# A change to a kernel

A Trainium2 kernel in raw Bass. Each change is traced through the code before it is run; then its result is given, and at the end why.

## The inputs

From the reference program:

~~~python
D_MODEL = 1024
BATCH = 1
SEQ = 256
DEPTH = 2
DEC_BATCH = 8
DEC_SEQ = 1
PAST_LEN = 2048
PAGE_SIZE = 128
N_EVEN = (DEPTH + 1) // 2
N_ODD = DEPTH // 2
MIX_A = D_MODEL // 2
MIX_B = D_MODEL - MIX_A
HG_HEAD_DIM = 128
HG_HEADS = MIX_A // HG_HEAD_DIM
GDN_HEAD_DIM = 128
GDN_HEADS = MIX_B // GDN_HEAD_DIM
GDN_CONV = 4
POOL_WINDOWS = (2, 4, 8, 16)
POOL_GROUPS = len(POOL_WINDOWS)
POOL_GROUP_DIM = D_MODEL // POOL_GROUPS
POOL_BUF = max(POOL_WINDOWS) - 1
D_FF = ((8 * D_MODEL // 3 + 127) // 128) * 128
IN_EVEN = 4 * MIX_A + 4 * MIX_B + 2 * GDN_HEADS
HG_CHUNK = 32
GDN_CHUNK = 64
EPS = 1e-6
kernel_name = 'hybrid_hgrn2_gdn_pool_decoder_step'
~~~

The reference program's inputs, by name, type and shape:

~~~text
x_prompt: float32 [1, 256, 1024]
x_sample: float32 [8, 1, 1024]
state_hgrn: float32 [1, 8, 4, 128, 128]
state_gdn: float32 [1, 8, 4, 128, 128]
state_gdn_conv: float32 [1, 8, 3, 1536]
state_pool: float32 [1, 8, 15, 1024]
hgrn_lb: float32 [1, 512]
w_in_even: float32 [1, 1024, 4104]
hgrn_norm_w: float32 [1, 128]
gdn_conv_w: float32 [1, 4, 1536]
gdn_a_log: float32 [1, 4]
gdn_dt_bias: float32 [1, 4]
gdn_norm_w: float32 [1, 128]
w_out_even: float32 [1, 1024, 1024]
pool_w_in: float32 [1, 1024, 1024]
pool_w_group: float32 [1, 4, 256, 256]
pool_scale: float32 [1, 1024]
norm_ffn1: float32 [2, 1024]
ffn1_w_gate: float32 [2, 1024, 2816]
ffn1_w_up: float32 [2, 1024, 2816]
ffn1_w_down: float32 [2, 2816, 1024]
norm_mix: float32 [2, 1024]
norm_ffn2: float32 [2, 1024]
ffn2_w_gate: float32 [2, 1024, 2816]
ffn2_w_up: float32 [2, 1024, 2816]
ffn2_w_down: float32 [2, 2816, 1024]
final_norm: float32 [1024]
~~~

## The kernel

This version passes the check below. Parts that the changes do not touch are left out, as marked.

~~~python
from contextlib import ExitStack
import numpy as np
import concourse.bass as bass
from concourse import mybir
F32 = mybir.dt.float32
F32R = mybir.dt.float32r
BF16 = mybir.dt.bfloat16
U16 = mybir.dt.uint16
ALU = mybir.AluOpType
ACT = mybir.ActivationFunctionType
P = 128
EPS = 1e-6
PROMPT, NSAMP = 256, 8
TOK = PROMPT + NSAMP
CH = PROMPT // P
D, DFF = 1024, 2816
KD, KF = D // P, DFF // P
BLK = 256
NB = DFF // BLK
HEADS, DH = 4, 128
MIX = D // 2
# ... lines 22 to 27 stand in the diff
LEVELS = 7
SLOT = 1024
ROW = 320
WARM = 12
RAW, SPL = 4, 4
LEAD = SPL - 1
READ = {2: 4, 4: 6, 5: 7}
GROUPS = (3, 2, 1, 0)
ORDER5 = (6, 7, 4, 5, 2, 3, 0, 1)
SUMB = (7, 5, 7, 7, 0, 0, 0)
POOLED = (7, 7, 8, 8, 7, 8, 6)
FFN_SLOTS = NB * 4 + KF
PROJ = [10, 11, 8, 9, 12, 13, 2, 3, 0, 1, 4, 5, 6, 7, 14, 15]
WO = [(0, 0), (1, 0), (0, 1), (1, 1), (2, 0), (2, 1), (3, 0), (3, 1)]
S_FFN = [0, FFN_SLOTS + 40, 2 * FFN_SLOTS + 40, 3 * FFN_SLOTS + 48]
S_PROJ = FFN_SLOTS
S_WOUT = S_PROJ + 32
S_PIN = 3 * FFN_SLOTS + 40
TOTAL = 4 * FFN_SLOTS + 48
assert S_PIN + 8 == S_FFN[3] and S_FFN[3] + FFN_SLOTS == TOTAL
C_NORM, C_SCALE, C_CONV, C_HGN, C_GDN, NPAR = 0, 56, 64, 112, 113, 114
def build(nc, A, O_):
    (state_hgrn, state_gdn, state_conv, state_pool, w_in, a_log, dt_bias, w_out, pool_in, pool_grp,
     f1g, f1u, f1d, f2g, f2u, f2d, x_t, params, conv_hist, pool_hist, w_ab) = A
    (y_prompt, y_sample, hg_p, gdn_p, conv_p, pool_p, hg_s, gdn_s, conv_s, pool_s) = O_
    FFN_W = [(f1g[0], f1u[0], f1d[0]), (f2g[0], f2u[0], f2d[0]),
             (f1g[1], f1u[1], f1d[1]), (f2g[1], f2u[1], f2d[1])]
    FFN_NORM = [0, 2, 3, 5]
    ctx = ExitStack()
    with ctx:
        def sb(name, shape, dt=F32, on=None):
            return (on or ctx).enter_context(nc.sbuf_tensor(name, shape, dt))
        def sem(name):
# ... lines 61 to 68 left out
        ident = sb("ident", [P, P])
        mean_w = sb("mean_w", [P, P])
        ones = sb("ones", [P, P])
        causal = sb("causal", [P, 2, P])
# ... lines 73 to 75 left out
        eps = sb("eps", [P, 1])
# ... lines 77 to 98 left out
        DEC = sb("DEC", [P, 8, P])
        AT = sb("AT", [P, 8, P])
        qscale = sb("qscale", [P, 1])
        headm = sb("headm", [96, HEADS])
# ... lines 103 to 124 left out
        QE = sb("QE", [P, 4, P])
# ... lines 126 to 146 left out
        RN = sb("RN", [P, TOK])
        part_sel = sb("part_sel", [P, 56])
        RN2 = sb("RN2", [P, TOK])
        KVH = sb("KVH", [P, 2, 32], F32R)
        KV3 = sb("KV3", [P, 2, 3, 32])
        KM = sb("KM", [96, HEADS, P], F32R)
# ... lines 153 to 155 left out
        SMALL = sb("SMALL", [P, 384])
# ... lines 157 to 159 left out
        ps = ctx.enter_context(nc.psum_tensor("ps", [P, 8, 512], F32))
        psA = ps[:, 4:6, :].rearrange("p b (i n) -> p (b i) n", n=P)
# ... lines 162 to 164 left out
        psX, psT, psV = [ps[:, b, :].rearrange("p (h n) -> p h n", n=P) for b in (4, 5, 6)]
# ... lines 166 to 175 left out
        def st(name):
            if name not in stage_sem:
                stage_sem[name] = sem(name)
            return stage_sem[name]
        PROW = VN[:, 0:2, :].rearrange("p i n -> p (i n)")[:, 0:KD * 23]
        block = ctx.enter_context(nc.Block())
        rstd2 = rstd[:, :].unsqueeze(1).broadcast_to([P, 2, TOK])
        def group_w(half):
            return (DEC, AT)[half][:, :, :].rearrange("p a b -> p (a b)").rearrange("p (a n) -> p a n", n=256)
# ... lines 185 to 206 left out
        def span(c):
            return slice(2 * P - 1, P - 1, -1) if c else slice(0, P)
        def tiles(a, l, side):
            return a.rearrange("p h (j two r) -> p h j two r", two=2, r=1 << l)[:, :, :, side, :]
        turned = [(slice(0, P), slice(0, P)), (slice(P, PROMPT), span(1)), (slice(PROMPT, TOK), slice(PROMPT, TOK))]
        def conv_acc(c):
            return (DEC, AT, VN)[c // 4][:, :, :].rearrange("p a b -> p (a b)")[:, c % 4 * PROMPT:(c % 4 + 1) * PROMPT]
        def conv_sums(g, c):
            return (DEC, AT, VN)[g][:, :, :].rearrange("p a b -> p (a b)").rearrange("p (k t) -> p k t", k=4)[:, :, span(c)]
        def both(a, step, l, mixed=False):
# ... lines 217 to 240 left out
        def _(sp):
# ... lines 242 to 280 left out
            for n, b in enumerate(PROJ):
                for half in range(2):
                    load(S_PROJ + 2 * n + half, half_block(w_in[0], b, half))
            for q, (n, half) in enumerate(WO):
# ... lines 285 to 297 left out
        def even_scalar(act, tick, link, norm, root):
            A = nc.scalar
            def slots(lo, hi):
                for q in range(lo, hi):
                    tick(S_PROJ + q)
            def tap0(c0):
                act.wait_ge(p_ready, c0 // 2 + 2 if c0 == 8 else (2 if c0 == 4 else 4))
                for c in range(c0, c0 + 4):
                    w = C_CONV + (CONV - 1) * CT + c
                    ins = A.activation(conv_acc(c), PT[:, 16 + c, 0:PROMPT], ACT.Identity, scale=par[:, w:w + 1])
                ins.then_inc(st("tap0"), 1)
            slots(0, 2)
            root(1)
            slots(2, 6)
            tap0(4)
            slots(6, 7)
            act.wait_ge(st("gate_rows"), 1)
            A.activation(GB[:, 6, :], GB[:, 7, :], ACT.Sigmoid).then_inc(st("gate_act"), 1)
            link(A.activation(GB[:, 1, :], GB[:, 0, :], ACT.Abs))
            link(A.activation(GB[:, 3, :], GB[:, 1, :], ACT.Exp, scale=-1.0))
            slots(7, 8)
            A.activation(ab8[:, 2:3], ab8[:, 1:2], ACT.Exp)
            A.activation(GB[:, 4, :], GB[:, 3, :], ACT.Ln, bias=1.0).then_inc(st("gate_act"), 1)
            slots(8, 10)
            tap0(0)
            slots(10, 14)
            tap0(8)
            act.wait_ge(st("conv"), 1)
            for g in range(2):
                for c in range(CH):
                    A.activation(C[:, 4 * g:4 * g + 4, c * P:(c + 1) * P], conv_sums(g, c), ACT.Silu)
            A.activation(C[:, 0:8, PROMPT:TOK], C[:, 0:8, PROMPT:TOK], ACT.Silu).then_inc(st("conv_silu"), 1)
            slots(14, 15)
            act.wait_ge(st("tok_T"), 1)
            A.copy(SMALL[:, 0:32], ps[:, 6, 0:32]).then_inc(st("gb_tok"), 1)
            act.wait_ge(st("conv_silu"), 1)
            A.activation(hn[:, :, :], C[:, 0:8, :], ACT.Square).then_inc(st("norm_sq"), 1)
            slots(15, 16)
            act.wait_ge(st("gb_rows_mm"), 1)
# ... lines 337 to 352 stand in the diff
                A.activation(C[:, 8:12, c * P:(c + 1) * P], conv_sums(2, c), ACT.Silu)
            A.activation(C[:, 8:12, PROMPT:TOK], C[:, 8:12, PROMPT:TOK], ACT.Silu).then_inc(st("conv_silu"), 1)
            def decay_state(j):
                act.wait_ge(st(f"samp_in{j if j < 6 else j - 6}"), 16 if j < 6 else 32)
                h = j % 4
                for b in range(NSAMP):
                    col = SMALL[:, 96 + 8 * h + b:97 + 8 * h + b] if j < 4 else GG[:, h, PROMPT + b:PROMPT + b + 1]
                    ins = A.activation(SV(j)[:, b, :], SV(j)[:, b, :], ACT.Identity, scale=col)
                ins.then_inc(st("samp_dec"), 1)
            act.wait_ge(st("bs"), 1)
            for j in range(4):
                decay_state(j)
                slots(22 + j, 23 + j)
            act.wait_ge(p_ready, 10)
            act.wait_ge(st("conv"), 2)
            act.wait_ge(st("crow"), 1)
            qa, fa = PT[:, 0:4, :], PT[:, 4:8, :]
            qpv, ksv = [a.rearrange("p (c h t) -> p c h t", c=CH, h=4) for a in (QP, KS)]
            for to, tok in turned:
                ins = A.activation(GG[:, :, to], fa[:, :, tok], ACT.Sigmoid)
            ins.then_inc(st("hg_g"), 1)
            for c in range(CH):
                A.activation(ksv[:, c], fa[:, :, span(c)], ACT.Sigmoid, scale=-1.0)
            A.activation(SMALL[:, 192:224].rearrange("p (h b) -> p h b", h=4), fa[:, :, PROMPT:TOK],
                         ACT.Sigmoid, scale=-1.0)
            slots(26, 27)
            act.wait_ge(st("tiles_T"), 1)
            A.copy(VT[:, :, :], psB).then_inc(st("tiles_copied"), 1)
            slots(27, 28)
            for c in range(CH):
                A.activation(qpv[:, c], qa[:, :, span(c)], ACT.Silu)
            A.activation(SMALL[:, 224:256].rearrange("p (h b) -> p h b", h=4), qa[:, :, PROMPT:TOK],
# ... lines 385 to 387 left out
            A.copy(READS, ps[:, 6, :]).then_inc(st("read_rows"), 1)
# ... lines 389 to 391 left out
            A.copy(HVT, psD).then_inc(st("tiles_copied"), 1)
            act.wait_ge(st("samp_vn"), 1)
            A.copy(KVH[:, 0, :].rearrange("p (h b) -> p h b", h=4), C[:, 4:8, PROMPT:TOK])
            A.copy(KVH[:, 1, :], WV[:, 0, :]).then_inc(st("kv_hi"), 1)
            slots(31, 32)
            act.wait_ge(st("kv_T"), 1)
            for h in range(HEADS):
# ... lines 399 to 402 left out
            def read_rows(y):
                act.wait_ge(st("samp_read"), y + 2)
                A.copy(HREADS[y], ps[:, 7, 0:128]).then_inc(st("read_rows"), 1)
            act.wait_ge(st("hg_att"), 1)
            def pack(l):
                A.copy(KP.rearrange("p (j two r) -> p j two r", two=2, r=1 << l), both(KS[:, 0:512], 512 + (1 << l), l, True))\
                    .then_inc(st("hg_pack"), 1)
            pack(0)
            for l in range(1, LEVELS):
                if 1 < l < LEVELS - 1:
                    act.wait_ge(st("inv_tc"), l)
                    A.copy(TP.rearrange("p (j two r) -> p j two r", two=2, r=1 << l), both(TU[:, 0:4, :].rearrange("p i n -> p (i n)"), 512 + (1 << l), l, True))\
# ... lines 415 to 421 left out
                A.copy(X, psX).then_inc(st("inv_xc"), 1)
                if l > 1:
                    act.wait_ge(st("inv_u"), l - 1)
                    if l < LEVELS - 1:
                        ins = A.copy(UP, psV)
                    else:
                        A.copy(U[:, 0:4, :], psV)
                        ins = A.copy(U[:, 4:8, :], psT)
# ... lines 430 to 433 left out
                if l == 1:
                    act.wait_ge(st("kv3"), 1)
                    A.copy(KVH[:, 0, :], SMALL[:, 192:224])
                    A.copy(KVH[:, 1, :].rearrange("p (h b) -> p h b", h=4), PT[:, 8:12, PROMPT:TOK])\
# ... lines 438 to 452 left out
            A.copy(S1[:, :, :], psA[:, 0:4, :]).then_inc(st("s1"), 1)
            act.wait_ge(st("tiles_T"), 5)
            A.copy(HKT, psC).then_inc(st("tiles_copied"), 1)
            act.wait_ge(st("hs_mm"), 1)
            A.copy(HS1, ps[:, 2, :]).then_inc(st("hs1"), 1)
            A.activation(RN2[0:1, 0:1], eps[0:1, 0:1], ACT.Sqrt)
            act.wait_ge(st("ho_mm"), 1)
            act.wait_ge(st("norm_ss"), 1)
            A.activation(hn[:, 0:4, 0:PROMPT], psC.rearrange("p (h c) t -> p h (c t)", h=4), ACT.Square)
            act.wait_ge(st("so"), 2)
            A.activation(hn[:, 0:4, PROMPT:TOK], O[:, 0:4, PROMPT:TOK], ACT.Square).then_inc(st("norm_sq"), 1)
            act.wait_ge(st("norm_ss"), 2)
            act.wait_ge(st("qk_n"), 2)
            A.activation(RN[:, 0:HALF], ps[:, 2, 0:HALF], ACT.Sqrt, bias=eps[:, 0:1], scale=1.0 / DH).then_inc(st("norm_root"), 1)
            samples_stored(act, (4, 5))
            def round_o(tiles):
                for k in tiles:
                    act.wait_ge(st("o_norm"), k + 1)
                    A.copy(x_hi[:, k, :], O[:, k, :]).then_inc(st("o_hi"), 1)
            round_o(range(2))
            act.wait_ge(st("o_mm"), 1)
            for c in range(CH):
                A.activation(hn[:, 4:8, c * P:(c + 1) * P], psA[:, 4 * c:4 * c + 4, :], ACT.Square)
            A.activation(hn[:, 4:8, PROMPT:TOK], O[:, 4:8, PROMPT:TOK], ACT.Square).then_inc(st("norm_sq"), 1)
            round_o(range(2, 4))
            act.wait_ge(st("norm_ss"), 3)
            A.activation(RN2[:, 0:HALF], ps[:, 6, 0:HALF], ACT.Sqrt, bias=eps[:, 0:1], scale=1.0 / DH).then_inc(st("norm_root"), 1)
# ... lines 480 to 498 left out
        def _(act):
            chain = [0]
            def link(ins):
                chain[0] += 1
                ins.then_inc(act_chain, 1)
                act.wait_ge(act_chain, chain[0])
            def tick(s, i=None):
# ... lines 506 to 511 left out
                nc.scalar.copy(w_hi[:, w % SPL, :], raw[:, w % RAW, :]).then_inc(hi_done, 1)
# ... lines 513 to 520 left out
            def norm(n, tiles=range(KD)):
                if tiles[0] == 0:
                    nc.scalar.activation(seed[:, :], eps[:, 0:1], ACT.Sqrt)
# ... lines 524 to 532 left out
            def root(n):
                act.wait_ge(ss_done, n + 1)
                nc.scalar.activation(rstd[:, :], ps[:, sum_bank(n), 0:TOK], ACT.Sqrt, bias=eps[:, 0:1]).then_inc(root_done, 1)
            def ffn(n):
# ... lines 537 to 542 left out
                def round_a(b, i=None):
                    act.wait_ge(prod_done, v(b + 1, i, 2))
                    f = 2 * (b - b0) if i is None else i * 4 + 2 * (b - b0)
                    nc.scalar.copy(a_hi[:, bass.ds(f, 2), :], pr[:, :, :]).then_inc(ahi_done, 1)
# ... lines 547 to 589 left out
            nc.scalar.activation(seed[:, :], eps[:, 0:1], ACT.Identity)
# ... lines 591 to 594 left out
            def quarter(s, y):
                nc.scalar.copy(w_hi[:, s, y * BLK:(y + 1) * BLK], raw[:, s, y * BLK:(y + 1) * BLK])\
# ... lines 597 to 632 left out
            nc.scalar.activation(rinv[:, 0:2], ps[:, 0:2, 0], ACT.Sqrt, bias=eps[:, 0:1]).then_inc(root_done, 1)
            act.wait_ge(rstd_done, 7)
            for c in range(CH):
# ... lines 636 to 639 left out
            nc.scalar.activation(rsam[:, :], ps[:, 6, 0:NSAMP], ACT.Sqrt, bias=eps[:, 0:1]).then_inc(root_done, 1)
            act.wait_ge(st("y_ok1"), 2)
            act.dma_start(y_prompt[0, P:2 * P, 512:D], PTf[:, D + 512:2 * D]).then_inc(st("y_out"), 16)
        def even_vector(dve, tick, link, residual, weighted, root_inverse):
# ... lines 644 to 649 left out
            def slots(lo, hi):
                for q in range(lo, hi):
                    if q > 5:
                        evacuate(q // 2 - 1)
                    tick(S_PROJ + q)
            def tap(c0, j):
                back = CONV - 1 - j
                for c in range(c0, c0 + 4):
                    w = C_CONV + j * CT + c
                    acc = conv_acc(c)[:, back:PROMPT]
                    ins = V.scalar_tensor_tensor(acc, PT[:, 16 + c, 0:PROMPT - back], par[:, w:w + 1], acc, ALU.mult,
                                                 ALU.add)
                return ins
            def evac(n):
                dve.wait_ge(used, S_PROJ + 2 * n + 2)
                b, z = PROJ[n], proj_bank(n)
                for to, tok in turned if b in (4, 5) else [(slice(0, TOK), slice(0, TOK))]:
# ... lines 667 to 672 left out
            V.tensor_tensor(WAB[:, :, 0:8], WAB[:, :, 0:8], par[:, 8:16].unsqueeze(2).broadcast_to([P, KD, 8]), ALU.mult)\
# ... lines 674 to 677 left out
            V.tensor_tensor(RN2[:, :], ps[:, 7, 0:TOK], rstd[:, :], ALU.mult).then_inc(st("gb_parts"), 1)
# ... lines 679 to 686 left out
            V.tensor_scalar(GB[:, 0, :], GB[:, 7, :], ab8[:, 0:1], None, ALU.add).then_inc(st("gate_rows"), 1)
# ... lines 688 to 695 left out
            link(V.tensor_tensor(GB[:, 2, :], GB[:, 2, :], GB[:, 4, :], ALU.add))
# ... lines 697 to 708 left out
            def wall(j):
                return par[:, C_CONV + j * CT:C_CONV + (j + 1) * CT].unsqueeze(2).broadcast_to([P, CT, NSAMP])
            cs = C[:, :, PROMPT:TOK]
            hist = CB[:, :, :].rearrange("p c (b r) -> p c b r", r=CONV - 1)
            tmp = SMALL[:, 256:256 + CT * NSAMP].rearrange("p (c b) -> p c b", c=CT)
            link(V.tensor_tensor(cs, PT[:, 16:28, PROMPT:TOK], wall(CONV - 1), ALU.mult))
            for j in range(CONV - 1):
                link(V.tensor_tensor(tmp, hist[:, :, :, j], wall(j), ALU.mult))
                ins = V.tensor_tensor(cs, cs, tmp, ALU.add)
                if j < CONV - 2:
                    link(ins)
            ins.then_inc(st("conv"), 1)
            dve.wait_ge(st("conv"), 1)
            dve.wait_ge(st("gate_rows"), 2)
            dve.wait_ge(st("gate_act"), 1)
            for y in range(2):
                ins = V.tensor_tensor(SMALL[0:8, 256 + 32 * y:288 + 32 * y].rearrange("p (h b) -> p h b", h=4),
                                      GB[:, 5 + y, PROMPT:TOK].unsqueeze(1).broadcast_to([8, 4, NSAMP]),
                                      ident[0:8, 4 * y:4 * y + 4].unsqueeze(2).broadcast_to([8, 4, NSAMP]), ALU.mult)
            ins.then_inc(st("gate_rows"), 1)
            slots(13, 14)
            evacuate(6)
            dve.wait_ge(st("crow"), 1)
            slots(14, 15)
            dve.wait_ge(st("tap0"), 3)
            link(tap(8, 2))
            slots(15, 16)
            evacuate(7)
            link(tap(8, 1))
            tap(8, 0).then_inc(st("conv"), 1)
            dve.wait_ge(st("gb_tok"), 1)
            tokv = SMALL[:, 0:32].rearrange("p (c y j) -> p c y j", c=2, y=2)
            beta = SMALL[:, 56:64]
            V.tensor_copy(beta.rearrange("p (c h) -> p c h", c=2), tokv[:, :, 1, 4:8])
            link(V.tensor_scalar(SMALL[:, 72:80].rearrange("p (c h) -> p c h", c=2), tokv[:, :, 1, 4:8], -1.0,
                                 None, ALU.mult))
# ... lines 745 to 760 stand in the diff
                    .then_inc(st("qk_n"), 1)
                slots(19 + y, 20 + y)
            dve.wait_ge(st("dec_exp"), 1)
            V.tensor_copy(SMALL[:, 80:84], DEC[:, 0:4, P - 1])
            link(V.tensor_copy(SMALL[:, 84:88], DEC[:, 4:8, 0]))
            def by_chunk(a):
                return a[:, :, :].rearrange("p (c h) n -> p c h n", c=CH)
            def masks(a):
                return a[:, :, :].unsqueeze(2).broadcast_to([P, CH, 4, P])
            link(V.tensor_tensor(by_chunk(AT), by_chunk(DEC), masks(strict),
                                 ALU.mult))
            link(V.tensor_tensor(by_chunk(DEC), by_chunk(DEC), masks(causal),
                                 ALU.mult))
            slots(21, 24)
            dve.wait_ge(st("gram_mm"), 1)
            for i in range(8):
                ins = V.scalar_tensor_tensor(AT[:, i, :], psA[:, i, :], SMALL[:, 72 + i:73 + i], AT[:, i, :],
                                             ALU.mult, ALU.mult)
            link(ins)
            V.tensor_tensor(AT[:, 0:4, :], AT[:, 0:4, :], AT[:, 4:8, :], ALU.add).then_inc(st("gdn_in"), 1)
            slots(24, 25)
            dve.wait_ge(st("gram_mm"), 2)
            V.tensor_tensor(DEC[:, :, :], DEC[:, :, :], psB, ALU.mult).then_inc(st("gdn_in"), 1)
            slots(25, 26)
            dve.wait_ge(st("ebl"), 1)
            dve.wait_ge(st("qk_n"), 2)
            V.tensor_tensor(QE[:, :, :], QE[:, :, :], C[:, 0:4, P:2 * P], ALU.mult).then_inc(st("gdn_in"), 1)
            smp = slice(PROMPT, TOK)
            def hb(ap):
                return ap.rearrange("p (h b) -> p h b", h=4)
            vn, kq, tmp2 = WV[:, 0, :], WV[:, 1, :], WV[:, 2, :]
            V.tensor_tensor(hb(kq), C[:, 4:8, smp], C[:, 0:4, smp], ALU.mult).then_inc(st("samp_kq"), 1)
            dve.wait_ge(st("qk_zero"), 1)
            for bh in range(2):
                for y in range(2):
                    ins = V.tensor_copy(QK4[:, :, bh, :, 2 * bh + y],
                                        C[:, 4 * y:4 * y + 4, PROMPT + 4 * bh:PROMPT + 4 * bh + 4])
# ... lines 798 to 800 left out
            rdq = SMALL[:, 352:384]
            def hbb(ap):
                return ap.rearrange("p h (bh bl) -> p h bh bl", bh=2)
            def kv_parts(y, keys, values):
# ... lines 805 to 809 left out
                V.tensor_copy(k3[:, 0:2, :], hi[:, 0, :].unsqueeze(1).broadcast_to([P, 2, 32]))
                V.tensor_copy(v3[:, 0:3:2, :], hi[:, 1, :].unsqueeze(1).broadcast_to([P, 2, 32]))
                V.tensor_tensor(hb(k3[:, 2, :]), keys, hb(hi[:, 0, :]), ALU.subtract)
                V.tensor_tensor(hb(v3[:, 1, :]), values, hb(hi[:, 1, :]), ALU.subtract).then_inc(st("kv3"), 1)
            def kv_rows(y):
# ... lines 815 to 817 left out
                if y:
                    V.tensor_tensor(KM[:, :, :], ps[0:96, 7, 256:384].unsqueeze(1).broadcast_to([96, HEADS, P]),
                                    headm[:, :].unsqueeze(2).broadcast_to([96, HEADS, P]), ALU.mult)
                V.tensor_tensor(VM[:, :, :], ps[0:96, 7, 384:512].unsqueeze(1).broadcast_to([96, NSAMP, P]),
                                diagm[:, :].unsqueeze(2).broadcast_to([96, NSAMP, P]), ALU.mult)\
                    .then_inc(st("kv_rows"), 1)
            idb = ident[:, :].unsqueeze(1).broadcast_to([P, 8, P])
            def mask(m, n=4):
                return lvl[:, m, :].bitcast(U16).unsqueeze(1).broadcast_to([P, n, P])
            def halves(m, l, side, n=4):
                return half_cols(lvl[:, m, :].bitcast(U16), l, side).unsqueeze(1).broadcast_to([P, n, P >> (l + 1), 1 << l])
            def parts_of(bank, l):
                v = bank.rearrange("p h (c j r) -> p h c j r", c=CH, r=1 << l)
# ... lines 831 to 843 left out
            for side, m in ((0, LEVELS), (1, 0)):
                ins = V.copy_predicated(tiles(UP, 1, side), halves(m, 1, side), tiles(AT[:, 0:4, :], 1, side))
# ... lines 846 to 848 left out
            V.copy_predicated(T[:, 4:8, :], mask(LEVELS), psX)
            V.copy_predicated(T[:, 0:4, :], mask(0), psX).then_inc(st("inv_tc"), 1)
            slots(29, 30)
            dve.wait_ge(st("hg_in"), 1)
            link(V.tensor_scalar(SMALL[:, 224:256], SMALL[:, 224:256], DH ** -0.5, None, ALU.mult))
            V.tensor_tensor(WV[:, 3, :], SMALL[:, 192:224], SMALL[:, 224:256], ALU.mult).then_inc(st("samp_kq"), 1)
            link(V.tensor_scalar(QP, QP, DH ** -0.5, None, ALU.mult))
            V.tensor_tensor(*[a.rearrange("p (c h t) -> p c h t", c=CH, h=4) for a in (QG, QP)],
                            GG[:, :, 0:PROMPT].rearrange("p h (c t) -> p c h t", c=CH), ALU.mult).then_inc(st("hg_q"), 1)
            dve.wait_ge(st("qk_zero"), 2)
            hq = SMALL[:, 224:256].rearrange("p (y z bh bl) -> p y z bh bl", y=2, z=2, bh=2)
# ... lines 860 to 863 left out
            rdh = SMALL[:, 256:288].rearrange("p (y z bh bl) -> p y z bh bl", y=2, z=2, bh=2)
# ... lines 865 to 874 left out
            V.tensor_tensor(vn, tmp2, SMALL[:, 128:160], ALU.mult).then_inc(st("samp_vn"), 1)
# ... lines 876 to 881 left out
            def decay_state(j):
                dve.wait_ge(st(f"samp_in{j if j < 6 else j - 6}"), 16 if j < 6 else 32)
                V.tensor_tensor(SV(j), SV(j), GG[:, j - 4, PROMPT:TOK].unsqueeze(2).broadcast_to([P, NSAMP, P]), ALU.mult)\
                    .then_inc(st("dec5"), 1)
            def new_state(j):
# ... lines 887 to 891 left out
                V.tensor_tensor(SV(j), SV(j), psD, ALU.add).then_inc(st("samp_new"), 1)
            kv_rows(0)
            evacuate(15)
            for r in range(LEVELS + 1):
# ... lines 896 to 909 left out
                if r == LEVELS:
                    dve.wait_ge(st("tiles_T"), 4)
                    read_columns(1)
                    V.tensor_tensor(KT[:, :, :], psA, SMALL[:, 80:88].unsqueeze(2).broadcast_to([P, 8, P]), ALU.mult)\
                        .then_inc(st("kt"), 1)
                    dve.wait_ge(st("vn_mm"), 1)
                    V.tensor_tensor(VN[:, 0:4, :], psB[:, 0:4, :], beta[:, 0:4].unsqueeze(2).broadcast_to([P, 4, P]),
# ... lines 917 to 931 left out
                if r == 1:
                    kv_parts(1, hb(SMALL[:, 192:224]), PT[:, 8:12, smp])
# ... lines 934 to 944 left out
            V.tensor_tensor(O[:, 4:8, smp], hb(rdq), hb(WV[:, 2, :]), ALU.add).then_inc(st("so"), 1)
            V.tensor_tensor(O[:, 0:4, smp], hb(SMALL[:, 256:288]), hb(WV[:, 4, :]), ALU.add).then_inc(st("so"), 1)
            totc = total(LEVELS - 1)[:, 4:8].unsqueeze(2).broadcast_to([P, 4, P])
# ... lines 948 to 950 left out
            link(V.tensor_tensor(VN[:, 4:8, :], psA[:, 4:8, :],
                                 SMALL[:, 52:56].unsqueeze(2).broadcast_to([P, 4, P]), ALU.mult))
            V.tensor_tensor(VT[:, 4:8, :], VT[:, 4:8, :], VN[:, 4:8, :], ALU.subtract).then_inc(st("rhs1"), 1)
            dve.wait_ge(st("s1"), 1)
            V.tensor_tensor(S2[:, :, :], S1[:, :, :], SMALL[:, 68:72].unsqueeze(2).broadcast_to([P, 4, P]), ALU.mult)
# ... lines 956 to 960 left out
            V.tensor_tensor(VN[:, 4:8, :], psB[:, 0:4, :], beta[:, 4:8].unsqueeze(2).broadcast_to([P, 4, P]), ALU.mult)\
                .then_inc(st("vn"), 1)
            dve.wait_ge(st("hs_mm"), 2)
            V.tensor_tensor(HS2, HS2, ps[:, 3, :], ALU.add).then_inc(st("hs2"), 1)
# ... lines 965 to 968 left out
            V.tensor_tensor(O[:, 0:4, 0:PROMPT], psC.rearrange("p (h c) t -> p h (c t)", h=4),
                            PT[:, 12:16, 0:PROMPT], ALU.mult)
            V.tensor_tensor(O[:, 0:4, smp], O[:, 0:4, smp], PT[:, 12:16, smp], ALU.mult).then_inc(st("o_gated"), 1)
            def factors(y):
                f = (RN, RN2)[y][:, 0:HALF]
                dve.wait_ge(st("norm_root"), y + 2)
                V.reciprocal(f, f).then_inc(st("norm_r"), 1)
# ... lines 976 to 994 left out
            V.tensor_tensor(S2[:, :, :], S2[:, :, :], psB[:, 4:8, :], ALU.add).then_inc(st("s2"), 1)
            factors(1)
            dve.wait_ge(st("norm_sq"), 3)
            for c in range(CH):
                V.tensor_tensor(O[:, 4:8, c * P:(c + 1) * P], psA[:, 4 * c:4 * c + 4, :], PT[:, 28:32, c * P:(c + 1) * P],
# ... lines 1000 to 1023 left out
        def odd_vector(dve, tick, link, residual, root_inverse):
# ... lines 1025 to 1034 left out
            end = PAD + PROMPT
            for m, gi in enumerate(GROUPS):
                pair, w = slice(2 * gi, 2 * gi + 2), WINDOWS[gi]
# ... lines 1038 to 1043 left out
                u, us = up[:, pair, PAD:PAD + PROMPT], up[:, pair, PAD + PROMPT:]
                out = hn[:, pair, :]
                hs = SMALL[:, 64 + 16 * gi:80 + 16 * gi].rearrange("p (k b) -> p k b", k=2)
                if m == 0:
                    dve.wait_ge(st("hist_sums"), 1)
                if gi == 0:
                    V.memset(out[:, :, 0:1], 0.0)
                    V.tensor_tensor(out[:, :, 1:PROMPT], u[:, :, 0:PROMPT - 1], u[:, :, 1:PROMPT], ALU.subtract)
                    V.scalar_tensor_tensor(out[:, :, PROMPT:TOK], us, -1.0, hs, ALU.mult, ALU.add)\
# ... lines 1053 to 1055 left out
                for step in range(gi + 1):
                    back = 1 << step
                    lo = 2 * back - 1
                    link(V.tensor_tensor(dst[:, pair, lo:end], src[:, pair, lo:end], src[:, pair, lo - back:end - back],
                                         ALU.add))
                    src, dst = dst, (wb if dst is wa else wa)
                win = src[:, pair, PAD:PAD + PROMPT]
                first = V.tensor_tensor(win[:, :, 0:16], win[:, :, 0:16], cnt[:, gi, :].unsqueeze(1).broadcast_to([P, 2, 16]), ALU.mult)
                V.scalar_tensor_tensor(out[:, :, PROMPT:TOK], us, 1.0 / w - 1.0, hs, ALU.mult, ALU.add)
                link(first)
                V.scalar_tensor_tensor(out[:, :, 0:PROMPT], win, 1.0 / w, u, ALU.mult, ALU.subtract).then_inc(st("pool_d"), 1)
# ... lines 1067 to 1073 left out
        def _(dve):
            chain = [0]
            def link(ins):
                chain[0] += 1
                ins.then_inc(dve_chain, 1)
                dve.wait_ge(dve_chain, chain[0])
# ... lines 1080 to 1086 left out
            def residual(scale, ended, n=None, tiles=range(KD)):
                for z in tiles:
# ... lines 1089 to 1091 left out
                    nc.vector.scalar_tensor_tensor(x[:, d, :], ps[:, (z + 2) % 8 if n == 5 else d, 0:TOK], sc, x[:, d, :], ALU.mult, ALU.add)\
# ... lines 1093 to 1104 left out
            def root_inverse(n):
                dve.wait_ge(root_done, n + 1)
                nc.vector.reciprocal(rstd[:, :], rstd[:, :]).then_inc(rstd_done, 1)
# ... lines 1108 to 1167 left out
            def constants():
                dve.wait_ge(st("consts"), 1)
                link(nc.vector.tensor_tensor(fold[:, :], ident[:, 0:32], ident[:, 32:64], ALU.add))
                link(nc.vector.tensor_tensor(fold[:, :], fold[:, :], ident[:, 64:96], ALU.add))
                link(nc.vector.tensor_tensor(fold[:, :], fold[:, :], ident[:, 96:128], ALU.add))
                f3 = fold[0:96, :].rearrange("p (h b) -> p h b", h=4)
                nc.vector.tensor_tensor(headm[:, :], f3[:, :, 0], f3[:, :, 1], ALU.add)
                link(nc.vector.tensor_tensor(diagm[:, :], f3[:, 0, :], f3[:, 1, :], ALU.add))
                for b in range(2, NSAMP):
                    if b < 4:
                        nc.vector.tensor_tensor(diagm[:, :], diagm[:, :], f3[:, b, :], ALU.add)
                    ins = nc.vector.tensor_tensor(headm[:, :], headm[:, :], f3[:, :, b], ALU.add)
# ... lines 1180 to 1182 left out
                for gi, w in enumerate(WINDOWS):
# ... lines 1184 to 1188 left out
            nc.vector.memset(eps[:, :], EPS)
# ... lines 1190 to 1226 left out
            nc.vector.reciprocal(rinv[:, :], rinv[:, :]).then_inc(rstd_done, 1)
            dve.wait_ge(rstd_done, 7)
            for c in range(CH):
# ... lines 1230 to 1233 left out
            nc.vector.reciprocal(rsam[:, :], rsam[:, :]).then_inc(rstd_done, 1)
            dve.wait_ge(rstd_done, 8)
            dve.wait_ge(xwhi_done, 8 * 7)
            nc.vector.tensor_tensor(PTf[:, 2 * D:2 * D + KD * NSAMP].rearrange("p (k b) -> p k b", k=KD),
                                    XH[:, :].rearrange("p (k t) -> p k t", k=KD)[:, :, PROMPT:TOK],
                                    rsam[:, :].unsqueeze(1).broadcast_to([P, KD, NSAMP]), ALU.mult).then_inc(st("y_ok1"), 1)
        def even_tensor(pe, mm, three, blk_slot, first_slots, xw_slot):
            tr = nc.tensor.transpose
# ... lines 1242 to 1244 left out
            def slots(lo, hi):
                for q in range(lo, hi):
                    n = q // 2
                    if q == 30:
                        pe.wait_ge(st("inv_tc"), 1)
                    elif n >= 2 and q % 2 == 0:
                        pe.wait_ge(p_ready, n - 1)
                    blk_slot(S_PROJ + q, q % 2, proj_bank(n))
            ch = [(c, h) for c in range(2) for h in range(4)]
            hc = [(h, c) for h in range(4) for c in range(2)]
            pe.wait_ge(st("wab"), 1)
            for k in range(KD):
                j = 32 * (k % 4)
                ins = mm(ps[j:j + 32, 7, 0:TOK], WAB[:, k, :], x[:, k, :], start=k < 4, stop=k > 3)
            ins.then_inc(st("gb_mm"), 1)
            slots(4, 6)
            def rows_of(g):
                return part_sel[:, 24 - 8 * g:56 - 8 * g]
            pe.wait_ge(st("consts"), 2)
            pe.wait_ge(st("gb_parts"), 1)
            mm(ps[0:8, 7, 0:TOK], fold[:, 0:8], RN2[:, :], start=True, stop=True).then_inc(st("gb_mm"), 1)
            slots(6, 14)
            slots(14, 16)
            pe.wait_ge(st("gate_act"), 1)
            pe.wait_ge(st("gate_rows"), 2)
            for c in range(2):
                for y, row in ((0, 5), (1, 6)):
                    ins = tr(ps[:, 6, 16 * c + 8 * y:16 * c + 8 * y + 8], GB[:, row, c * P:(c + 1) * P], ident[0:8, 0:8])
            ins.then_inc(st("tok_T"), 1)
            pe.wait_ge(st("gate_rows"), 3)
            mm(ps[:, 7, 0:64], ones[0:8, :], SMALL[0:8, 256:320], start=True, stop=True).then_inc(st("gb_rows_mm"), 1)
            slots(16, 17)
            pe.wait_ge(st("gb_tok"), 1)
            gt = SMALL[:, 0:32].rearrange("p (c y j) -> p c y j", c=2, y=2)
# ... lines 1279 to 1286 stand in the diff
            pe.wait_ge(st("bs"), 1)
# ... lines 1288 to 1301 stand in the diff
                for h in range(4):
                    rows = slice(32 * h, 32 * h + 32)
                    for i in range(2):
                        one = 32 * h + 4 * t0 + 8 * i
                        ins = mm(ps[:, 4 + h, i * HALF:(i + 1) * HALF], ident[rows, one:one + 1].broadcast_to([32, P]),
                                 RN[rows, 0:HALF], start=True, stop=True)
                ins.then_inc(st("norm_bc"), 1)
                slots(20 + y, 21 + y)
            pe.wait_ge(st("qk_n"), 2)
            for i, (c, h) in enumerate(ch):
                kk = C[:, 4 + h, c * P:(c + 1) * P]
                ins = mm(psA[:, i, :], kk, kk, start=True, stop=True)
            ins.then_inc(st("gram_mm"), 1)
            for i, (c, h) in enumerate(ch):
                ins = mm(psB[:, i, :], C[:, 4 + h, c * P:(c + 1) * P], C[:, h, c * P:(c + 1) * P], start=True,
                         stop=True)
            ins.then_inc(st("gram_mm"), 1)
            slots(22, 26)
            pe.wait_ge(st("gdn_in"), 2)
            pe.wait_ge(st("conv_silu"), 2)
            for i, (c, h) in enumerate(ch):
                ins = tr(psB[:, i, :], C[:, 8 + h, c * P:(c + 1) * P], ident[:, :])
# ... lines 1324 to 1331 stand in the diff
                mm(ps[:, 7, 128 + 32 * y:160 + 32 * y], ones[:, :], WV[:, 1 + 2 * y, :], start=True, stop=True)\
                    .then_inc(st("samp_kq_mm"), 1)
            def kv_rows(y):
                pe.wait_ge(st("kv3"), y + 1)
                if y:
                    pe.wait_ge(st("kv_rows"), 1)
                for z in range(2):
                    ins = tr(ps[0:96, 7 if y or z else 6, 256 + 128 * z:384 + 128 * z], KV3[:, z].rearrange("p a b -> p (a b)"),
                             ident[:, :])
                ins.then_inc(st("kv_T"), 1)
            slots(27, 28)
            pe.wait_ge(st("tiles_copied"), 1)
            key_query(0)
            slots(28, 29)
            pe.wait_ge(st("samp_dec"), 4)
            pe.wait_ge(st("qk4"), 1)
            for h in range(4):
                for bh in range(2):
                    for bl in range(4):
                        ins = mm(ps[32 * bl:32 * bl + 4, 6, h * P:(h + 1) * P], QK4[:, h, bh, bl, :],
                                 SV(h)[:, 4 * bh + bl, :], start=bh == 0, stop=bh == 1)
            ins.then_inc(st("samp_read"), 1)
            slots(29, 30)
            pe.wait_ge(st("read_rows"), 1)
            for h in range(4):
                ins = tr(ps[:, 6, h * P:(h + 1) * P], READS[:, h * P:(h + 1) * P], ident[:, :])
            ins.then_inc(st("read_T"), 1)
            slots(30, 31)
            pe.wait_ge(p_ready, 15)
            for i, (h, c) in enumerate(hc):
                ins = tr(psD[:, i, :], PT[:, 8 + h, c * P:(c + 1) * P], ident[:, :])
            ins.then_inc(st("tiles_T"), 1)
            slots(31, 32)
            kv_rows(0)
            def read_back(y):
                pe.wait_ge(st("read_rows"), y + 2)
                tr(ps[:, 7, 256 + y * P:256 + (y + 1) * P], HREADS[y], ident[:, :]).then_inc(st("read_T"), 1)
            for r in range(LEVELS + 1):
# ... lines 1370 to 1372 left out
                if inverse:
                    pe.wait_ge(st("inv_tc"), r)
                    for h in range(4):
                        ins = mm(psX[:, h, :], AT[:, h, :], both(T[:, 4 + h, :], (1 << r) - 512, r), start=True, stop=True)
                    ins.then_inc(st("inv_x"), 1)
                if 2 <= r < LEVELS - 1:
                    pe.wait_ge(st("inv_pack"), r - 1)
                    for h in range(4):
                        ins = tr(psV[:, h, :], TP[:, h * P:(h + 1) * P], ident[:, :])
                    ins.then_inc(st("inv_u"), 1)
                if r == LEVELS - 1:
                    for c, bank in ((1, psV), (0, psT)):
                        for h in range(4):
                            ins = tr(bank[:, h, :], T[:, 4 * (1 - c) + h, :], ident[:, :])
                    ins.then_inc(st("inv_u"), 1)
                if r == LEVELS:
                    pe.wait_ge(st("inv"), LEVELS)
                    for i, (c, h) in enumerate(ch):
                        ins = tr(psA[:, i, :], C[:, 4 + h, c * P:(c + 1) * P], ident[:, :])
# ... lines 1392 to 1404 left out
                def attention(lo, hi):
                    for h in range(lo, hi):
                        one, two = slice(h * P, (h + 1) * P), slice((4 + h) * P, (5 + h) * P)
# ... lines 1408 to 1457 left out
            for h in range(4):
                ins = mm(psA[:, h, :], KT[:, h, :], VN[:, h, :], start=True, stop=True)
# ... lines 1460 to 1462 left out
            for i in range(8):
                ins = tr(psC[:, i, :], KS[:, (4 * (i % 2) + i // 2) * P:(4 * (i % 2) + i // 2 + 1) * P], ident[:, :])
            ins.then_inc(st("tiles_T"), 1)
            pe.wait_ge(st("s1"), 1)
            for h in range(4):
                ins = mm(psA[:, 4 + h, :], C[:, 4 + h, P:2 * P], S1[:, h, :], start=True, stop=True)
# ... lines 1469 to 1488 left out
            def mean_squares(y, bank):
                pe.wait_ge(st("norm_sq"), y + 2)
                for i in range(2):
                    for h in range(4):
                        ins = mm(ps[32 * h:32 * h + 32, bank, 0:HALF], rows_of(i),
                                 hn[:, 4 * y + h, i * HALF:(i + 1) * HALF], start=i == 0, stop=i == 1)
                ins.then_inc(st("norm_ss"), 1)
            def factors(y, f):
                pe.wait_ge(st("norm_r"), y + 2)
                for h in range(4):
                    rows = slice(32 * h, 32 * h + 32)
                    for i in range(2):
                        row = 32 * h + 8 * i
                        ins = mm(ps[:, 4 * y + h, i * HALF:(i + 1) * HALF], ident[rows, row:row + 1].broadcast_to([32, P]),
                                 f[rows, 0:HALF], start=True, stop=True)
# ... lines 1504 to 1506 left out
            for h in range(4):
                mm(psA[:, h, :], VN[:, h, :], DEC[:, h, :], start=True, stop=True)
            for h in range(4):
                if h == 1:
                    mean_squares(0, 2)
                mm(psA[:, 4 + h, :], S1[:, h, :], QE[:, h, ::-1], start=True, stop=False)
                ins = mm(psA[:, 4 + h, :], VN[:, 4 + h, :], DEC[:, 4 + h, ::-1], start=False, stop=True)
# ... lines 1514 to 1516 left out
            factors(0, RN[:, :])
# ... lines 1518 to 1521 left out
            for q, (n, half) in enumerate(WO):
# ... lines 1523 to 1526 left out
                for k4 in range(4):
# ... lines 1528 to 1530 left out
                    if (q, k4) == (1, 2):
                        pe.wait_ge(st("s2"), 1)
                        pe.wait_ge(st("o_gated"), 2)
                        factors(1, RN2[:, :])
# ... lines 1535 to 1539 left out
        def odd_tensor(pe, mm, three, first_slots, xw_slot):
            tr = nc.tensor.transpose
# ... lines 1542 to 1552 left out
            for m, g in enumerate(GROUPS):
# ... lines 1554 to 1560 left out
        def _(pe):
# ... lines 1562 to 1675 left out
            def back(c, tiles):
                for d in tiles:
                    ins = nc.tensor.transpose(ps[:, 2 + 2 * c + d // 4, d % 4 * P:(d % 4 + 1) * P],
                                              XH[:, d * TOK + c * P:d * TOK + (c + 1) * P], ident[:, :])
                return ins
            def token_sums(z):
                for c in range(CH):
# ... lines 1683 to 1698 left out
            for z in (6, 0, 7):
                ins = mm(ps[:, 6, 0:NSAMP], mean_w[:, :], hn[:, z, PROMPT:TOK], start=z == 6, stop=z == 7)
            ins.then_inc(ss_done, 1)
        @block.gpsimd
        def _(pool):
            G = nc.gpsimd
            n_chain = [0]
            def link(ins):
                n_chain[0] += 1
                ins.then_inc(pool_chain, 1)
                pool.wait_ge(pool_chain, n_chain[0])
            link(G.memset(ident[:, :], 0.0))
            G.affine_select(out=ident[:, :], in_=ident[:, :], compare_op=ALU.not_equal, fill=1.0, base=0,
# ... lines 1712 to 1718 left out
            def sum_squares(n):
                acc = hn[:, tile_of(n, 0), :]
                pool.wait_ge(sq_done, 8 * n + 1)
                for z in range(1, POOLED[n]):
                    pool.wait_ge(sq_done, 8 * n + z + 1)
                    ins = G.tensor_tensor(acc, acc, hn[:, tile_of(n, z), :], ALU.add)
# ... lines 1725 to 1728 left out
            G.memset(causal[:, :, :], 1.0)
            link(G.memset(strict[:, :, :], 1.0))
            for c, d in ((0, 1), (1, -1)):
                G.affine_select(out=causal[:, c, :], in_=causal[:, c, :], compare_op=ALU.is_ge, fill=0.0, base=0,
# ... lines 1733 to 1736 left out
            link(G.tensor_copy(lvl[:, 2 * LEVELS, :], ident[:, :]))
# ... lines 1738 to 1748 left out
            link(G.memset(qscale[:, :], 1.0))
            for h in range(4):
                ins = G.memset(qscale[32 * h:32 * h + 16, :], DH ** -0.5)
# ... lines 1752 to 1781 left out
            G.tensor_copy(CROW.rearrange("p (c r) -> p c r", c=CT), PT[:, 16:16 + CT, PROMPT - 3:TOK]).then_inc(st("crow"), 1)
# ... lines 1783 to 1785 left out
            for l in range(LEVELS):
                out = total(l)
                if l == 0:
                    gv = GG[:, :, 0:PROMPT].rearrange("p h (c j two) -> p c h j two", c=CH, two=2)
                    out, sides = out.rearrange("p (c h j) -> p c h j", c=CH, h=4), (gv[:, :, :, :, 0], gv[:, :, :, :, 1])
# ... lines 1791 to 1830 left out
            sums = SMALL[:, 64:128].rearrange("p (k b) -> p k b", k=KD)
            for gi, w in enumerate(WINDOWS):
                pair = slice(2 * gi, 2 * gi + 2)
                rows = [hist[:, pair, :, PBUF - 1 - t] for t in range(w - 1)]
                ins = G.tensor_copy(sums[:, pair, :], rows[0])
                for row in rows[1:]:
                    link(ins)
                    ins = G.tensor_tensor(sums[:, pair, :], sums[:, pair, :], row, ALU.add)
# ... lines 1839 to 1845 left out
            G.tensor_copy(PROW.rearrange("p (k r) -> p k r", k=KD), up[:, :, PAD + PROMPT - PBUF:PAD + TOK]).then_inc(st("prow"), 1)
# ... lines 1847 to 1855 left out
_OUTS = [(1, PROMPT, D), (P, KD * NSAMP), (1, 1, HEADS, DH, DH), (1, 1, HEADS, DH, DH), (P, CT * (CONV - 1 + NSAMP)),
         (P, KD * (PBUF + NSAMP)), (1, NSAMP, HEADS, DH, DH), (1, NSAMP, HEADS, DH, DH), (1, NSAMP, CONV - 2, 3 * MIX),
         (1, NSAMP, PBUF - 1, D)]
def slots(w):
    return w.reshape(len(w), 2, 4, P, -1, BLK).transpose(0, 4, 1, 3, 2, 5).reshape(len(w), -1, SLOT)
def padded(a):
    return np.pad(a, ((0, 0), (0, -a.shape[1] % 64)))
def layout(inputs):
# ... lines 1864 to 1871 left out
    rows = norms + [inputs["final_norm"], inputs["pool_scale"][0], inputs["gdn_conv_w"][0], inputs["hgrn_norm_w"],
                    inputs["gdn_norm_w"]]
    out["params"] = padded(np.concatenate([r.reshape(-1, P) for r in rows]).T)
# ... lines 1875 to 1878 left out
def gather(outs):
    outs[1] = rows_of(outs[1], KD)[:, None]
    conv, pooled = rows_of(outs[4], CT), rows_of(outs[5], KD)
# ... lines 1882 to 1885 left out
def rows_of(a, k):
    return a.reshape(P, k, -1).transpose(2, 1, 0).reshape(-1, k * P)
def kernel(**inputs):
# ... lines 1889 to 1891 left out
    arrays, ins, outs = {}, [], []
# ... lines 1893 to 1896 left out
    for i, shape in enumerate(_OUTS):
# ... lines 1898 to 1901 left out
~~~

## The check

Each version is built for the chip and then run in the instruction-level simulator with its race detector on. The run must end, and the outputs must be finite and agree with the reference within bounds. A version can fail by a data race, a semaphore race, a deadlock, NaN or inf, wrong values, a read of memory that it has not written, or a refusal by the build. The simulator fills memory that was never written with NaN and refuses most reads of bytes that still belong to an earlier tile. The race detector takes semaphore waits and drains, with what follows from them, as order. Queue order serves between TensorE's matmuls and transposes, except in the row-tile case below; on another engine it does not order a compute instruction's write after an earlier compute instruction's read, whatever the distance. It also counts as data races, when nothing orders them, two engines on one PSUM bank and 32-partition quadrant, reads included; two matmuls from different row tiles of one tiling mode into one bank and quadrant; and two Pool instructions in which different Q7 cores both read or both write the same 16 partitions, the cores being counted from each operand's start partition. A wait on an engine's compute instruction covers its earlier compute instructions. Most reads of SBUF or PSUM bytes last written under another tensor's name are refused, padding included.

## Change 1, to the kernel above

~~~diff
--- before.py
+++ after.py
@@ -22,6 +22,7 @@
 CONV = 4
 CT = 3 * MIX // P
 HALF = TOK // 2
+NSUM = 272
 WINDOWS = (2, 4, 8, 16)
 PBUF = max(WINDOWS) - 1
 PAD = PBUF + 1
@@ -337,16 +338,19 @@
             A.activation(SMALL[:, 96:128], ps[:, 7, 0:32], ACT.Exp)
             A.copy(SMALL[:, 128:160], ps[:, 7, 32:64]).then_inc(st("bs"), 1)
             act.wait_ge(st("cum_mm"), 2)
-            A.activation(QE[:, :, :], psA[:, 4:8, :], ACT.Exp)
-            A.activation(SMALL[:, 64:68], psA[:, 0:4, P - 1], ACT.Exp)
-            A.activation(SMALL[:, 68:72], psA[:, 4:8, 0], ACT.Exp).then_inc(st("ebl"), 1)
-            slots(16, 18)
+            A.copy(RN2[:, 0:PROMPT], ps[:, 5, 0:PROMPT]).then_inc(st("cum_rows"), 1)
+            slots(16, 17)
+            act.wait_ge(st("norm_ss"), 1)
+            A.activation(RN[:, 0:HALF], ps[:, 7, NSUM:NSUM + HALF], ACT.Sqrt, bias=eps[:, 0:1]).then_inc(st("norm_root"), 1)
+            act.wait_ge(st("cum_mm"), 3)
+            A.activation(QE[:, :, :], ps[:, 4:8, P:2 * P], ACT.Exp)
+            A.activation(SMALL[:, 64:68], ps[:, 4:8, P - 1], ACT.Exp)
+            A.activation(SMALL[:, 68:72], ps[:, 4:8, P], ACT.Exp).then_inc(st("ebl"), 1)
+            slots(17, 18)
             act.wait_ge(st("ncum"), 1)
             A.activation(SMALL[:, 48:56], SMALL[:, 40:48], ACT.Exp, scale=-1.0).then_inc(st("ebt"), 1)
             act.wait_ge(st("dec_diff"), 1)
             A.activation(DEC[:, :, :], DEC[:, :, :], ACT.Exp).then_inc(st("dec_exp"), 1)
-            act.wait_ge(st("norm_ss"), 1)
-            A.activation(RN[:, 0:HALF], ps[:, 7, 0:HALF], ACT.Sqrt, bias=eps[:, 0:1]).then_inc(st("norm_root"), 1)
             slots(18, 22)
             act.wait_ge(st("conv"), 2)
             for c in range(CH):
@@ -745,16 +749,17 @@
             dve.wait_ge(st("cum_mm"), 1)
             V.tensor_scalar(SMALL[:, 40:48], ps[:, 6, 32:40], -1.0, None, ALU.mult).then_inc(st("ncum"), 1)
             dve.wait_ge(st("ncum"), 1)
+            slots(16, 17)
+            dve.wait_ge(st("norm_root"), 1)
+            link(V.reciprocal(RN[:, 0:HALF], RN[:, 0:HALF]))
+            V.tensor_scalar(RN[:, 0:HALF], RN[:, 0:HALF], qscale[:, 0:1], None, ALU.mult).then_inc(st("norm_r"), 1)
             dve.wait_ge(st("ebl"), 1)
             dve.wait_ge(st("conv_silu"), 1)
             for i in range(8):
-                ins = V.tensor_scalar(DEC[:, i, :], psA[:, i, :], SMALL[:, 40 + i:41 + i], 0.0, ALU.add, ALU.min)
+                c, h = divmod(i, HEADS)
+                ins = V.tensor_scalar(DEC[:, i, :], ps[:, 4 + h, c * P:(c + 1) * P], SMALL[:, 40 + i:41 + i], 0.0, ALU.add, ALU.min)
             ins.then_inc(st("dec_diff"), 1)
-            slots(16, 18)
-            dve.wait_ge(st("norm_root"), 1)
-            link(V.reciprocal(RN[:, 0:HALF], RN[:, 0:HALF]))
-            V.tensor_scalar(RN[:, 0:HALF], RN[:, 0:HALF], qscale[:, 0:1], None, ALU.mult).then_inc(st("norm_r"), 1)
-            slots(18, 19)
+            slots(17, 19)
             for y, t0 in ((0, 4), (1, 0)):
                 dve.wait_ge(st("norm_bc"), y + 1)
                 V.tensor_tensor(C[:, t0:t0 + 4, :], C[:, t0:t0 + 4, :], ps[:, 4:8, 0:TOK], ALU.mult)\
@@ -1279,8 +1284,10 @@
             for c in range(CH):
                 ins = mm(ps[:, 6, 32 + 4 * c:36 + 4 * c], causal[:, c, :], gt[:, c, 0, 0:4], start=True, stop=True)
             ins.then_inc(st("cum_mm"), 1)
-            for i, (c, h) in enumerate(ch):
-                ins = mm(psA[:, i, :], gt[:, c, 0, h:h + 1].broadcast_to([P, P]), causal[:, c, :], start=True, stop=True)
+            for c in range(CH):
+                for h in range(4):
+                    ins = mm(ps[32 * h:32 * h + 32, 5, c * P:(c + 1) * P], gt[:, c, 0, h:h + 1].broadcast_to([P, 32]),
+                             causal[:, c, :], start=True, stop=True)
             ins.then_inc(st("cum_mm"), 1)
             pe.wait_ge(st("norm_sq"), 1)
             pe.wait_ge(st("consts"), 3)
@@ -1288,14 +1295,22 @@
             for y in range(2):
                 for i in range(2):
                     for h in range(4):
-                        ins = mm(ps[32 * h:32 * h + 32, 7, 0:HALF], rows_of(2 * y + i),
+                        ins = mm(ps[32 * h:32 * h + 32, 7, NSUM:NSUM + HALF], rows_of(2 * y + i),
                                  hn[:, 4 * y + h, i * HALF:(i + 1) * HALF], start=y + i == 0, stop=y + i == 2)
             ins.then_inc(st("norm_ss"), 1)
-            slots(17, 20)
+            slots(17, 18)
+            pe.wait_ge(st("norm_root"), 1)
+            pe.wait_ge(st("ncum"), 1)
+            pe.wait_ge(st("cum_rows"), 1)
+            for h in range(4):
+                rows = slice(32 * h, 32 * h + 32)
+                ins = mm(ps[:, 4 + h, 0:PROMPT], ident[rows, 32 * h:32 * h + 1].broadcast_to([32, P]), RN2[rows, 0:PROMPT],
+                         start=True, stop=True)
+            ins.then_inc(st("cum_mm"), 1)
+            slots(18, 20)
             pe.wait_ge(st("norm_r"), 1)
             pe.wait_ge(st("dec_diff"), 1)
             pe.wait_ge(st("ebl"), 1)
-            pe.wait_ge(st("ncum"), 1)
             for y, t0 in ((0, 4), (1, 0)):
                 if y:
                     pe.wait_ge(st("qk_n"), 1)
@@ -1324,8 +1339,8 @@
             ins.then_inc(st("tiles_T"), 1)
             slots(26, 27)
             pe.wait_ge(st("gdn_in"), 1)
-            for i in range(8):
-                ins = tr(psA[:, i, :], AT[:, i, :], ident[:, :])
+            for i in range(4):
+                ins = tr(psX[:, i, :], AT[:, i, :], ident[:, :])
             ins.then_inc(st("tiles_T"), 1)
             def key_query(y):
                 pe.wait_ge(st("samp_kq"), y + 1)
~~~

### Trace

1. Hunks in order.
 - New constant `NSUM = 272`.
 - ACT: after `cum_mm` 2, it copies bank 5 columns 0:256 into `RN2` (new semaphore `cum_rows`), runs tick 16, takes the norm root from bank 7 columns 272:404, waits for `cum_mm` 3, and writes `QE` and `SMALL[:, 64:72]` from banks 4..7. Tick 17 follows.
 - DVE: tick 16 and the `RN` reciprocal and scale now precede `DEC`, which reads `ps[:, 4 + h, c*P:(c+1)*P]`. Ticks 17 and 18 follow.
 - PE: the cumulative sums go to bank 5, one quadrant per head. The norm sums go to 272:404 of bank 7. After slot 17 there is a broadcast into banks 4..7 (`cum_mm` 3), then slots 18 and 19.
 - PE: four transposes of `AT` into `psX` replace eight into `psA`.

2. Do the compact sums hold the right values? For c=0, h=0 the output is partitions 0:32, columns 0:128. For c=0, h=3 it is partitions 96:128. For c=1, h=3 it is columns 128:256. The stationary operand `gt[:, c, 0, h:h+1].broadcast_to([P, 32])` makes all 32 rows of quadrant h equal to head h's cumulative sum. The second `start=True` in a quadrant clears bits over the bank and leaves data, as the Trainium skill's PSUM page states, and no group accumulates across it. All 128 partitions and 256 columns are written before the ACT copy reads them.

3. Does the broadcast pick correctly? For h=2 the rows are 64:96 and the stationary column is `ident[rows, 64:65]`, which has its one at partition 64. The result is `RN2[64, 0:256]` on all partitions of bank 6. The other 31 rows contribute zero times finite values. Every row read was written under the name `RN2`. N=256 fp32 fits one 2 KiB bank.

4. Are the indices remapped consistently? Old `psA[:, i]` had i = 4c+h. New `QE` reads columns 128:256 of banks 4..7, which is chunk 1. `SMALL[:, 64:68]` reads column 127, the old tile 0..3 at P-1. `SMALL[:, 68:72]` reads column 128, the old tiles 4..7 at 0. DEC with i=0 reads bank 4 columns 0:128; i=3 reads bank 7; i=4 gives (1,0), bank 4 columns 128:256; i=7 gives bank 7 columns 128:256. All match.

5. Is `RN2` free when ACT writes it? DVE wrote it for `gb_parts`, and PE read it in the fold matmul. That matmul precedes the one carrying `cum_mm` 2, and matmuls complete in program order, so ACT's wait covers the read. PE reads the new rows after `cum_rows` 1. The next printed ACT write to `RN2` is the one-element Sqrt after `hs_mm`, long past waits on later PE work.

6. Bank conflicts at the third sum step, bank by bank.
 - Bank 5: its reader is the ACT copy, closed by the `cum_rows` wait.
 - Bank 6: ACT read 0:32 under `gb_tok`, waited for earlier. DVE read 32:40 under `ncum`, now waited for before the write.
 - Bank 7: ACT read 0:64 under `bs`. The norm root read is under `norm_root`, also waited for.
 - Bank 4: the old program also wrote it in this stretch, after slot 16 with its `p_ready` 7 and the `gb_tok` wait, without a further one. Old slot 17 continued projection n=8 while bank 4 was live.

7. Could the unevacuated projection n=8 sit in banks 4..7? `proj_bank` is not printed. Slot 16 runs before the `gb_tok` wait, with bank 6 live, and after `gb_rows_mm`, with bank 7 live. The old `psA` writes into banks 4 and 5 with `start=True` came between its two halves. That rules out all four. Projection n=9 is ruled out likewise: old `psA` and the norm sums were live at slot 18, and bank 6's reader was waited for only afterwards. Projection n=7 ended before writes to banks 6 and 7, and old sums filled 4 and 5 at the same gate. Closed.

8. Row tiles: the broadcast uses row tile h only into bank 4+h. The earlier full-height matmuls into banks 5, 6 and 7 are followed by cross-engine waits that cover them. The later `norm_bc` matmuls use the same row tile h for bank 4+h, and follow `dec_diff` and `ebl`. No two different row tiles of one mode meet in one bank unordered.

9. ACT against DVE on banks 4..7: DVE forms `DEC` after `ebl` 1, whose instruction is the last ACT read. Its earlier work after `norm_root` touches `RN` and `qscale` in SBUF. `qscale` is still ordered through `consts` 3, then `norm_ss`, then `norm_root`. The `link` on the reciprocal orders it before the scale. `DEC` still follows `conv_silu`, so the conv sums have been read.

10. Does the norm relocation disturb anything? Columns 272:404 stay in bank 7's 512. Its first matmuls come after `bs` 1, so ACT is done with the bank. Per quadrant, y+i=0 starts and three accumulate, as before. The ACT read uses the same range.

11. Is there a cycle? PE: `cum_mm` 2, norm sums, slot 17, then waits for `norm_root`, `ncum` and `cum_rows`. ACT reaches `norm_root` after tick 16 and `norm_ss` 1; none needs `cum_mm` 3. DVE sends `ncum` before tick 16. The body of `tick` is partly omitted, but the old PE ran slot 19 before `norm_bc` 1 while DVE's tick 19 came after it, so ticks run at least one ahead, and `LEAD` is 3. Slot 17 therefore needs at most tick 16, which both engines issue without `cum_mm` 3. Then `cum_mm` 3 releases ACT, `ebl` releases DVE, and ticks 17 and 18 feed slots 20 and 21. `evacuate(8)` at tick 18 needs slot 17, already issued. No cycle.

12. Semaphore values: `cum_mm` rises 1, 2, 3 from PE alone. `cum_rows` has one increment and one wait. `norm_root` 1 now has waiters on both DVE and PE, for the same increment. No wait can be met by another one.

13. Are the dropped `AT` transposes needed? DVE adds `AT[:, 4:8]` into `AT[:, 0:4]` before `gdn_in` 1, so tiles 0..3 hold both chunks. The printed consumers use `AT[:, 0:4]` and `psX`, bank 4. Lines 831 to 848 are partly omitted, but the printed copies into both halves of `T` take `psX`. The next printed `psT` use is a fresh transpose at the last level. The `tiles_T` count is unchanged.

14. Forecast: no fault is found. The riskiest access is the broadcast into banks 6 and 7, closed by `pe.wait_ge(st("ncum"), 1)` and `pe.wait_ge(st("norm_root"), 1)`. The residual risk is an unseen reader of old bank 5 transposes or an unseen tick wait. The version should pass.

Verdict before the run: it passes the check (chance of passing: 88 in 100).

### Result

The version passed the check. It also gave the right result on a Trainium2 chip.

## Why change 1 passed

A near version failed with a data race:

~~~text
PsumBankConflict: PSUM bank conflict (core 0): PE WRITE(ps) and the earlier Activation READ(ps) both use PSUM bank 7, partitions 0-31, and nothing orders them: the earlier instruction is Activation instruction #179 and engine PE is only synchronized with Activation instructions through #176.
Prior Instruction I-1259 : ACT TensorCopy out=[dt.float32@SMALL_set+128:[[384, 128], [1, 32]]] in=[dt.float32@ps_set+3616:[[4096, 128], [1, 32]]]  update:S[bs]++1
[cut]
~~~

From that version to this one:

~~~diff
--- before.py
+++ after.py
@@ -339,5 +339,5 @@
             A.copy(SMALL[:, 128:160], ps[:, 7, 32:64]).then_inc(st("bs"), 1)
             act.wait_ge(st("cum_mm"), 2)
-            A.copy(RN2[:, 0:PROMPT], ps[:, 6, P:P + PROMPT]).then_inc(st("cum_rows"), 1)
+            A.copy(RN2[:, 0:PROMPT], ps[:, 5, 0:PROMPT]).then_inc(st("cum_rows"), 1)
             slots(16, 17)
             act.wait_ge(st("norm_ss"), 1)
@@ -1287,9 +1287,10 @@
             for c in range(CH):
                 for h in range(4):
-                    ins = mm(ps[32 * h:32 * h + 32, 6, (1 + c) * P:(2 + c) * P], gt[:, c, 0, h:h + 1].broadcast_to([P, 32]),
+                    ins = mm(ps[32 * h:32 * h + 32, 5, c * P:(c + 1) * P], gt[:, c, 0, h:h + 1].broadcast_to([P, 32]),
                              causal[:, c, :], start=True, stop=True)
             ins.then_inc(st("cum_mm"), 1)
             pe.wait_ge(st("norm_sq"), 1)
             pe.wait_ge(st("consts"), 3)
+            pe.wait_ge(st("bs"), 1)
             for y in range(2):
                 for i in range(2):
@@ -1299,5 +1300,5 @@
             ins.then_inc(st("norm_ss"), 1)
             slots(17, 18)
-            pe.wait_ge(st("bs"), 1)
+            pe.wait_ge(st("norm_root"), 1)
             pe.wait_ge(st("ncum"), 1)
             pe.wait_ge(st("cum_rows"), 1)
~~~

The tightest place is bank 7. ACT reads it for `bs`, PE then writes the norm sums at columns 272:404, ACT reads those, and PE broadcasts head 3 into columns 0:256. Disjoint columns do not help: the check's rule, and the Trainium skill's PSUM page, count a conflict by bank and quadrant, reads included.

`pe.wait_ge(st("bs"), 1)` before the sums closes the first pair. In the near version it stood only after `slots(17, 18)`. The message names Activation READ #179, from `ps_set+3616`: 7*512+32, the copy `ps[:, 7, 32:64]` that increments `bs`. PE was synchronized only through #176. The PE instruction is not named; it is likely the first norm sum.

`pe.wait_ge(st("norm_root"), 1)` closes the last pair. The near version's printed lines have no such wait there, so head 3's broadcast likely also met ACT's root read (not run).

The near version also put the cumulative rows in bank 6, where DVE's `ps[:, 6, 32:40]` read for `ncum` was not yet waited for: likely a second conflict (not run). Here they go to bank 5, and `ncum`, `cum_rows` and `norm_root` all precede the broadcast. DVE's `DEC` reads follow `ebl`, after ACT's last read of banks 4 to 7.

The trace in hindsight. The forecast was right. Steps 6 and 10 decided it: each reader of banks 5, 6 and 7 is matched with the wait that precedes the next PE write, `bs` before the sums included. Step 7 inferred where projections 7 to 9 lie without `proj_bank`, step 9 used `consts` 3 whose increments are left out, step 11 inferred the tick distance, and step 13 rested partly on left-out lines about `AT` and `psT`. The pass settles for the simulator the doubts of step 14, an unseen bank 5 reader and an unseen tick wait; the chip run gave right values too.

To carry over. When PSUM results are packed into a bank that another engine still reads, or a new broadcast spans several banks, list every pending reader of each bank and quadrant and check that its wait stands before the first PE write, even where the columns are disjoint.
